# A change to a kernel

A Trainium2 kernel in raw Bass. Each change is traced through the code before it is run; then its result is given, and at the end why.

## The inputs

From the reference program:

~~~python
D_MODEL = 1024
BATCH = 1
SEQ = 256
DEPTH = 4
N_MIXERS = 3
BLOCK = 128
N_BUCKETS = 32
MAX_DISTANCE = 128
N_BIAS_CH = 16
DA_HEADS = 8
DA_QK_DIM = 64
DA_V_DIM = 2 * DA_QK_DIM
SB_HEADS = 16
SB_DIM = D_MODEL // SB_HEADS
SW_Q_HEADS = 16
SW_KV_HEADS = 4
SW_DIM = 64
SW_WINDOW = 128
D_FF = 2752
CONV_W = 3
EPS = 1e-6
NEG = -1e30
N_A = (DEPTH + 2) // 3
N_B = (DEPTH + 1) // 3
N_C = DEPTH // 3
DEPTH_2 = 1
D_MIX = D_MODEL
N_ATTN_HEADS = 8
ATTN_HEAD_DIM = 64
D_ATTN = N_ATTN_HEADS * ATTN_HEAD_DIM
D_POOL = D_MIX - D_ATTN
POOL_WINDOWS = (2, 4, 8, 16)
N_POOL_GROUPS = len(POOL_WINDOWS)
POOL_GROUP_DIM = D_POOL // N_POOL_GROUPS
D_IN = 3 * D_ATTN + D_POOL
MOBA_BLOCK = 256
MOBA_TOPK = 3
Q_CHUNK = 32
N_MEM = 256
XA_HEADS = 4
XA_HEAD_DIM = D_MODEL // XA_HEADS
D_FF_2 = 2816
MACARON_WEIGHT = 0.5
RMS_EPS = 1e-6
_drawn_inputs = setup_inputs
def setup_inputs(seed=0):
    out = dict(first_inputs(seed))
    for name, value in second_inputs(seed + 1).items():
        if name != "x":
            out[name + "_2"] = value
    return out
def setup_inputs(seed=0):
    import zlib
    import numpy as np
    out = dict(_drawn_inputs(seed))
    spreads = {}
    factors = {'sw_sinks': 4.658}
    for name, (base, spread) in spreads.items():
        noise = np.random.default_rng([zlib.crc32(name.encode()), seed]).standard_normal(out[name].shape)
        drawn = base * np.exp(spread * noise) if base else spread * noise
        out[name] = __import__('jax').numpy.asarray(drawn.astype(out[name].dtype))
    for name, factor in factors.items():
        out[name] = (out[name] * factor).astype(out[name].dtype)
    return out
~~~

## The kernel

This version passes the check below. Parts that the changes do not touch are left out, as marked.

~~~python
import math
from contextlib import ExitStack
import numpy as np
import concourse.bass as bass
from concourse import mybir
P = 128
T = 256
D = 1024
KC = D // P
QB = T // P
BW = 256
BE = KC * BW
RING = 3
DEPTH = 4
F1, F2 = 2752, 2816
NSTEP = 11
NLOOP, LSTEPS = 2, 4
PE_NLOOP, PE_LSTEPS = 3, 2
NCH = 2 * NSTEP
HD = 64
N_BUCKETS, MAX_DIST = 32, 128
NEG = -1e30
EPS = 1e-6
TW = 384
# ... lines 25 to 28 left out
G_ATTN, G_FFN, G_FINAL = 0, 4, 8
(G_FFN1_PRE, G_FFN1_POST, G_MIX_PRE, G_MIX_POST, G_XA_PRE, G_MEM, G_XA_POST, G_FFN2_PRE,
 G_FFN2_POST) = range(9, 18)
# ... lines 32 to 39 stand in the diff
    def prep(src, gain, a, r):
        out.append(dict(kind="prep", src=src, gain=gain, act=a, fill=c["fill"][a], stat=c["stat"], tree=c["tree"],
                        x=c["x"], r=r))
        c["fill"][a] += 1
        c["tree"] += 1
        c["stat"] += 1
        return c["stat"] - 1
    def lin(a, blocks, stat=None, r=0, r_of=None):
        c["roots"] += stat is not None
        out.append(dict(kind="lin", r_of=stat if r_of is None else r_of, act=a, fill=c["fill"][a] - 1, n=c["n"],
                        u=c["u"], blocks=blocks, stat=stat, r=r,
                        roots=c["roots"], x=c["x"], y=c["y"]))
        c["n"] += len(blocks)
        if blocks[0][0] == "proj":
            c["x"] += 4
        elif blocks[0][0] == "y":
            c["y"] += 4
        else:
            c["u"] += len(blocks)
    def attend(kind, a, heads, **kw):
        out.append(dict(kind=kind, act=a, fill=c["fill"][a], sg=c["sg"], kg=c["kg"], u=c["u"], heads=heads, y=c["y"],
                        stat=c["stat"], **kw))
        c["fill"][a] += 1
        if kind == "soft":
            c["sg"] += heads // 2
        if kw.get("diff") is not None:
            c["y"] += 8
# ... lines 67 to 73 stand in the diff
        c["u"] += NCH
        c["f"] += NCH
        c["hd"] += NSTEP
        c[dst] += 4
    def scale_x(src, gain, weight):
        bank = 4 if out[-1]["kind"] == "ffn" else 3
        out.append(dict(kind="post", bank=bank, src=src, gain=gain, weight=weight, stat=c["stat"], x=c["x"], y=c["y"],
                        added=c["added"]))
        c["added"] += 4 if src == "y" else 0
        c["stat"] += 1
# ... lines 84 to 124 left out
    for before, ph in zip(out, out[1:]):
# ... lines 126 to 128 left out
    for i, ph in enumerate(out):
# ... lines 130 to 134 left out
def model_kernel(nc, io, out):
    phases, total = plan()
    NBLOCKS = total["n"]
    rT_count = {n: i + 1 for i, n in enumerate(ph["n"] for ph in phases
                                               if ph["kind"] == "lin" and any(b[0] == "v" for b in ph["blocks"]))}
    ok_count = {sg: i + 1 for i, sg in enumerate(ph["sg"] for ph in phases if ph["kind"] == "soft" and not ph.get("cross"))}
    ok_count["cnt"] = 5
    tree_of = {ph["stat"]: ph["tree"] for ph in phases if ph["kind"] == "prep"}
    with ExitStack() as ctx:
        def sb(name, shape, dt=F32):
            return ctx.enter_context(nc.sbuf_tensor("sb_" + name, shape, dt))
        def sem(name):
            return ctx.enter_context(nc.semaphore(name))
        raw = sb("raw", [P, RING, BE])
        w_hi = sb("w_hi", [P, RING, BE], F32R)
        w_lo = sb("w_lo", [P, RING, BE], F32R)
# ... lines 151 to 158 left out
        bias = sb("bias", [P, 16, T])
# ... lines 160 to 175 left out
        hh = sb("hh", [P, 4, T], F32R)
        hl = sb("hl", [P, 4, T], F32R)
# ... lines 178 to 181 left out
        hid = work[:, 2560:3072].rearrange("p (c t) -> p c t", c=2)
# ... lines 183 to 187 left out
        memT = bias[:, 0:8, :]
# ... lines 189 to 194 left out
        sq = qT
# ... lines 196 to 198 left out
        inv_cnt = bias[:, 8:12, :]
        table_sb = v[0:16, 0, 0:TW]
# ... lines 201 to 207 stand in the diff
        s_first = sem("s_first")
        s_cin = sem("s_cin")
# ... lines 210 to 217 left out
        s_tab_out = sem("s_tab_out")
        s_bias_in = sem("s_bias_in")
        s_bias_ok = sem("s_bias_ok")
        s_lam = sem("s_lam")
        s_memT = sem("s_memT")
# ... lines 223 to 230 stand in the diff
        u_free = sem("u_free")
        x_ready = sem("x_ready")
        y_ready = sem("y_ready")
        y_scaled = sem("y_scaled")
# ... lines 235 to 241 stand in the diff
        r_ready = sem("r_ready")
        rT_done = sem("rT_done")
# ... lines 244 to 250 left out
        hh_ready = sem("hh_ready")
        hl_ready = sem("hl_ready")
        scores_ready = sem("scores_ready")
        biased = sem("biased")
# ... lines 255 to 287 left out
        s_out = sem("s_out")
        block = ctx.enter_context(nc.Block())
# ... lines 290 to 299 stand in the diff
            return ph["n"] + (2 * NSTEP + s0 if s0 >= NSTEP - 2 else 3 * s0 + 6)
        def turn_lag(ph):
# ... lines 302 to 306 left out
        def cols(ph, s0):
            return (ph["F"] - (NSTEP - 1) * 2 * P) // 2 if s0 == NSTEP - 1 else P
        def ffn_steps(eng, up, down):
            up(0, 0)
            up(1, 0)
            with eng.Fori(0, NLOOP) as i:
                for d in range(LSTEPS):
                    up(d + 2, LSTEPS * i)
                    down(d, LSTEPS * i)
            up(NSTEP - 1, 0)
            for s in range(NSTEP - 3, NSTEP):
                down(s, 0)
        @block.sync
        def _(sp):
            def load(a, s, dst, src):
                if a >= RING:
                    wait_block(sp, a - RING, s)
                sp.dma_start(dst, src).then_inc(raw_ready[a % RING], 16)
            def slot(a, k):
                return raw[:, a % RING, :].rearrange("p (k n) -> p k n", k=k)
            def small_loads():
                sp.wait_ge(s_rows, 2)
                sp.dma_start(gain_rows[4:8, :], io["ffn_norm"]).then_inc(s_gin, 16)
                sp.dma_start(gain_rows[8:9, :], io["final_norm"].unsqueeze(0)).then_inc(s_gin, 16)
# ... lines 331 to 345 left out
                sp.dma_start(sink[:, :], io["sw_sinks"].to_broadcast([P, 16])).then_inc(s_misc, 16)
                sp.dma_start(poolw[:, :, :], io["pool_w_2"][0].rearrange("g c d -> c g d")).then_inc(s_misc, 16)
            sp.dma_start(x_rows, io["x"][0].rearrange("(b p) d -> p b d", p=P)).then_inc(s_xin, 16)
            for ph in phases:
                if ph["kind"] == "lin":
                    for i, (_, (w, l), c0, _) in enumerate(ph["blocks"]):
                        if ph["n"] + i == RING:
                            small_loads()
                        src = io[w][l][:, c0:c0 + BW].rearrange("(k p) n -> p k n", p=P)
                        load(ph["n"] + i, 0, slot(ph["n"] + i, KC), src)
                elif ph["kind"] == "ffn":
                    def up(s0, s, ph=ph):
                        n = cols(ph, s0)
                        for part in range(2):
                            w, l, c0 = ph["up"][part]
                            b = up_block(ph, s0, part)
                            src = io[w][l][:, bass.ds(c0 + 2 * P * s0 + 2 * P * s, 2 * n)]
                            load(b, s, slot(b, KC)[:, :, 0:2 * n], src.rearrange("(k p) n -> p k n", p=P))
                    def down(s0, s, ph=ph):
                        n = cols(ph, s0)
                        w, l = ph["down"]
                        b = down_block(ph, s0)
                        src = io[w][l][bass.ds(2 * P * s0 + 2 * P * s, 2 * n), :]
                        load(b, s, slot(b, 2)[0:n, :, :], src.rearrange("(k p) n -> p k n", p=n))
                    ffn_steps(sp, up, down)
                elif ph.get("moba"):
                    moba_lo = 8 * (ph["fill"] + 1)
                elif ph.get("src") == "mem":
# ... lines 374 to 376 left out
            sp.dma_start(out[0].rearrange("(b p) d -> p b d", p=P), x_rows).then_inc(s_out, 16)
            sp.wait_ge(s_out, 16)
# ... lines 379 to 391 stand in the diff
                ins = pool.tensor_scalar(inv_cnt[:, g, :], dist, float(2 << g), None, ALU.min)
            ins.then_inc(s_bias_ok, 1)
        @block.gpsimd
        def _(pool):
            links = [0]
            def link(ins):
# ... lines 398 to 411 stand in the diff
            link(pool.memset(ident[:, :], 0.0))
            pool.affine_select(out=ident[:, :], in_=ident[:, :], compare_op=ALU.not_equal, fill=1.0, base=0,
                               pattern=[[-1, P]], channel_multiplier=1).then_inc(s_const, 1)
            pool.memset(ones[:, :], 1.0).then_inc(s_const, 1)
            link(pool.memset(upper[:, :], 1.0))
            pool.affine_select(out=upper[:, :], in_=upper[:, :], compare_op=ALU.is_ge, fill=0.0, base=0,
                               pattern=[[-1, P]], channel_multiplier=1).then_inc(s_const, 1)
            link(pool.memset(one_col[:, :], 0.0))
# ... lines 420 to 463 stand in the diff
                    if ph["n"] == 0:
                        pool.wait_ge(s_bias_in, 16)
                        mask_bias()
                elif kind == "soft":
                    for g in range(ph["heads"] // 2):
                        pool.wait_ge(rs_ready, ph["sg"] + g + 1)
                        if g >= 2:
                            pool.wait_ge(pt_done, ph["sg"] + g - 1)
# ... lines 472 to 475 left out
                elif kind == "stick":
                    for half in range(2):
# ... lines 478 to 481 left out
                        for g in range(4):
                            pool.wait_ge(a_exp, ph["kg"] + 4 * half + g + 1)
# ... lines 484 to 517 stand in the diff
            if warmed[0]:
                act.wait_ge(warm_done, warmed[0])
            warmed[0] += 1
            act.activation(warm_out[:, :], ones[:, 0:1], func).then_inc(warm_done, 1)
        def softmax_act(act, ph):
            G = ph["heads"] // 2
# ... lines 524 to 527 left out
            if ph["sg"] == 0:
# ... lines 529 to 532 left out
            def exps(g):
                sg = ph["sg"] + g
                act.wait_ge(negmax, sg + 1)
# ... lines 536 to 543 left out
            def copy_pt(g):
                sg = ph["sg"] + g
                act.wait_ge(pt_done, sg + 1)
                if g >= 2:
                    act.wait_ge(pv_done, sg - 1)
# ... lines 549 to 552 left out
            def out_hi(g):
                sg = ph["sg"] + g
                act.wait_ge(pv_done, sg + 1)
                if ph.get("diff") is not None:
                    act.activation(y[:, g, :], UB[2 + g % 2][:, 0:T], ACT.Copy).then_inc(y_ready, 1)
                    act.activation(sq[:, g, :], UB[2 + g % 2][:, 0:T], ACT.Square).then_inc(sub_sq, 1)
# ... lines 559 to 587 left out
        def stick_act(act, ph):
            a = ph["act"]
            for half in range(2):
# ... lines 591 to 603 left out
                for g in range(4):
                    t = tbuf[:, 2 * g:2 * g + 2, :]
                    act.wait_ge(t_exp, k0 + g + 1)
                    act.activation(t, t, ACT.Ln, bias=1.0).then_inc(t_ln, 1)
# ... lines 608 to 616 left out
        def _(act):
            act.dma_start(first_rows, io["attn_norm"]).then_inc(s_first, 16)
            def split(a, s=0):
                if a >= NBLOCKS:
                    return
                act.wait_ge(raw_ready[a % RING], 16 * (a // RING + 1) + 16 * s)
                if a >= RING:
                    act.wait_ge(blocks_done, a - RING + 1 + RING * s)
                act.activation(w_hi[:, a % RING, :], raw[:, a % RING, :], ACT.Copy).then_inc(hi_ready, 1)
            def root(si, bank=3, mul=1.0):
                act.wait_ge(ss_done, si + 1)
                if si >= 1:
                    act.wait_ge(r_ready, si)
# ... lines 630 to 636 left out
            def square_pair(src, i):
                act.activation(sq[:, 2 * i:2 * i + 2, :], src[:, 2 * i:2 * i + 2, :], ACT.Square).then_inc(sq_ready, 1)
            def prep_pair(ph, i):
                act.wait_ge(x_ready, ph["x"] - 4 + i + 1)
# ... lines 641 to 648 left out
            for ph in phases[1:]:
                kind = ph["kind"]
# ... lines 651 to 654 left out
                elif kind == "post":
                    warm(act, ACT.Sqrt)
                    for i in range(4):
# ... lines 658 to 660 left out
                        else:
                            act.wait_ge(x_ready, ph["x"] - 4 + i + 1)
# ... lines 663 to 683 left out
                elif kind == "ffn":
                    def up(s0, s, ph=ph):
                        b = up_block(ph, s0, 0)
                        if s0 == 0 and "ahead" not in ph:
                            split(b + 2)
                        split(b + 3, s)
                        if s0 == 0:
                            root(ph["stat"])
                        n = cols(ph, s0)
                        def newest_tap(c):
                            if ph["conv"] is None:
                                return
                            u = ph["u"] + 2 * s0 + c
                            f = ph["f"] + 2 * s0 + c
                            act.wait_ge(u_free, u + 1 + 2 * s)
                            if f >= 2:
                                act.wait_ge(hid_ready, f - 1 + 2 * s)
                            for h in range(2):
                                at = (2 * s0 + c) * 32
                                rw, rb = (ph["conv"] * 3 + 2) * 2 + h, 24 + ph["conv"] * 2 + h
                                act.activation(acc[0:n, c, h, :], us[0:n, c, h, :], ACT.Identity,
                                               scale=cw[0:n, bass.ds(at + rw + 64 * s, 1)],
                                               bias=cw[0:n, bass.ds(at + rb + 64 * s, 1)]).then_inc(conv_acc, 1)
                        newest_tap(0)
                        split(b + 4, s)
                        newest_tap(1)
                        for c in range(2):
                            f = ph["f"] + 2 * s0 + c
                            if ph["conv"] is not None:
                                act.wait_ge(conv_t0, 2 * f + 1 + 4 * s)
                                src = acc[0:n, c, 0, :]
                            else:
                                act.wait_ge(u_free, ph["u"] + 2 * s0 + c + 1 + 2 * s)
                                act.wait_ge(hid_ready, f - 1 + 2 * s)
                                src = us[0:n, c, 0, :]
                            act.activation(sil[0:n, c, :], src, ACT.Silu).then_inc(sil_ready, 1)
                        for c in range(2):
                            if c == 0 and s0 >= 2:
                                act.wait_ge(blocks_done, down_block(ph, s0 - 2) + 1 + 3 * s)
                            act.wait_ge(hid_ready, ph["f"] + 2 * s0 + c + 1 + 2 * s)
                            act.activation(hh[0:n, 2 * (s0 % 2) + c, :], hid[0:n, c, :], ACT.Copy).then_inc(hh_ready, 1)
                    def down(s0, s, ph=ph):
                        if s0 < NSTEP - 1:
                            split(down_block(ph, s0) + 3, s)
# ... lines 728 to 732 left out
        def _(pe):
# ... lines 734 to 740 left out
            def square_total(si):
                pe.wait_ge(sq_sum, tree_of[si] + 1)
                if si >= 1:
                    pe.wait_ge(sd_ready, si)
                pe.matmul(DB[3][:, 0:T], ones[:, :], sq[:, 0, :], start=True, stop=True, skip_group_check=True)\
                    .then_inc(ss_done, 1)
            def square_total_by_chunk(ph):
                pe.wait_ge(sd_ready, ph["stat"])
                for c in range(KC):
                    pe.wait_ge(sq_ready, 4 * ph["stat"] + c // 2 + 1)
# ... lines 751 to 753 left out
            def linear(ph):
# ... lines 755 to 757 left out
                for i, (typ, _, _, _) in enumerate(ph["blocks"]):
# ... lines 759 to 763 left out
                    elif i == 0:
                        pe.wait_ge(act_lo[a], 8 * (ph["fill"] + 1))
# ... lines 766 to 792 left out
            def ffn(ph):
                a = ph["act"]
                def up(s0, s):
                    n = cols(ph, s0)
                    for part in range(2):
                        b = up_block(ph, s0, part)
                        wait_block(pe, b, s)
                        wh, wl = weights(b, KC)
                        first_block = s0 == 0 and part == 0
                        order = ([(c, k) for k in range(KC) for c in range(2)] if first_block
                                 else [(c, k) for c in range(2) for k in range(KC)])
                        for c, k in order:
                            u = ph["u"] + 2 * s0 + c
                            if part == 0 and k == 0:
                                pe.wait_ge(u_free, u - 3 + 2 * s)
                            if first_block and (c, k) == (1, 0):
                                pe.wait_ge(x_ready, ph["x"] - 2)
                            if first_block and c == 0:
                                pe.wait_ge(act_hi[a], 8 * ph["fill"] + k + 1)
                                pe.wait_ge(act_lo[a], 8 * ph["fill"] + k + 1)
                            cs = slice(c * n, c * n + P)
                            ins = product(UB[u % 4][:, part * T:(part + 1) * T], wh[:, k, cs], wl[:, k, cs],
                                          a_hi[a][:, k, :], a_lo[a][:, k, :], k == 0 and part == 0, k == KC - 1)
                            if part == 1 and (c, k) == (0, KC - 1):
                                ins.then_inc(half_done, 1)
                        ins.then_inc(blocks_done, 1)
                        if s0 == 0 and part == 1:
                            square_total(ph["stat"])
                def down(s0, s):
                    n = cols(ph, s0)
                    b = down_block(ph, s0)
                    wait_block(pe, b, s)
                    wh, wl = weights(b, 2)
                    last = s0 == NSTEP - 1
                    order = ([(k, m) for i in range(4) for k in range(2) for m in (2 * i, 2 * i + 1)] if last
                             else [(k, m) for k in range(2) for m in range(KC)])
                    for k, m in order:
                        at = 2 * (s0 % 2) + k
                        if m == 0:
                            pe.wait_ge(hl_ready, ph["f"] + 2 * s0 + k + 1 + 2 * s)
                        first = first_down and s0 == 0 and k == 0 and m % 2 == 0
                        ins = product(DB[m // 2][:, (m % 2) * T:(m % 2 + 1) * T], wh[0:n, k, m * P:(m + 1) * P],
                                      wl[0:n, k, m * P:(m + 1) * P], hh[0:n, at, :], hl[0:n, at, :], first,
                                      last and k == 1)
                        if last and k == 1 and m in (1, 3, 5):
                            ins.then_inc(bank_done, 1)
                    ins.then_inc(blocks_done, 1)
# ... lines 840 to 859 left out
            def softmax(ph):
# ... lines 861 to 863 left out
                def scores(g):
                    if g == 0:
                        pe.wait_ge(u_free, ph["u"])
                    if g >= 2:
                        pe.wait_ge(biased, ph["sg"] + g - 1)
# ... lines 869 to 883 left out
                def turn(g):
                    pe.wait_ge(diag_ready, ph["sg"] + g + 1)
                    if g >= 1:
                        pe.wait_ge(pt_ready, ph["sg"] + g)
# ... lines 888 to 894 left out
                def values(g):
                    pe.wait_ge(pt_ready, ph["sg"] + g + 1)
# ... lines 897 to 899 left out
                    elif cross:
                        if g >= 1:
                            pe.wait_ge(act_lo[a], 8 * ph["fill"] + 4 * g)
                    elif g >= 2:
                        pe.wait_ge(act_lo[a], 8 * ph["fill"] + g - 1)
# ... lines 905 to 942 left out
                if ph.get("moba"):
                    pe.wait_ge(win_ok, 4)
                    pe.wait_ge(s_misc, 48)
                    pe.wait_ge(biased, ph["sg"] + G)
                    for g in range(4):
                        src = (win_a, win_b)[g % 2][:, g, :]
# ... lines 949 to 951 left out
            def stick(ph):
                a = ph["act"]
                for half in range(2):
# ... lines 955 to 984 left out
                    def values(g):
                        pe.wait_ge(a_ready, k0 + g + 1)
                        if half:
                            pe.wait_ge(act_lo[a], 8 * ph["fill"] + g + 1)
# ... lines 989 to 1016 left out
            def setup_rest():
                pe.wait_ge(s_tab_in, 32)
                pe.wait_ge(x_ready, 4)
# ... lines 1020 to 1024 left out
                for j in range(NCH):
                    at = j * P if j < NCH - 1 else (NCH - 2) * P + last
# ... lines 1027 to 1029 left out
                for c in range(KC):
                    at = NSTEP * 32 + (c % 4) * NG
# ... lines 1032 to 1053 left out
            pe.wait_ge(x_ready, total["x"])
            for c in range(KC):
                for q in range(QB):
                    at = q * D + c * P
                    ins = pe.transpose(DB[at // 512][:, at % 512:at % 512 + P], x[:, c, q * P:(q + 1) * P], ident[:, :])
            ins.then_inc(s_outT, 1)
        @block.vector
        def _(dve):
            links = [0]
            def link(ins):
                links[0] += 1
# ... lines 1065 to 1074 stand in the diff
                dve.wait_ge(r_ready, si + 1)
            def pairs(ap):
                return ap.rearrange("p (c t) -> p c t", c=2)
            def linear(ph):
                def take(i):
                    typ, _, _, j = ph["blocks"][i]
                    b, u = ph["n"] + i, ph["u"] + i
                    if typ == "v" and ("v" not in (t[0] for t in ph["blocks"][:i])):
                        if ph["n"] == 0:
                            dve.wait_ge(s_tab_out, 16)
# ... lines 1085 to 1093 left out
                    elif typ == "kdup":
                        for g in range(4):
                            for h in range(2):
                                ins = dve.tensor_tensor(kT[h * HD:(h + 1) * HD, g, :],
# ... lines 1098 to 1105 left out
                    elif typ == "proj":
                        xs = x[:, 2 * j:2 * j + 2, :]
                        dve.tensor_tensor(xs, pairs(o), xs, ALU.add).then_inc(x_ready, 1)
                    elif typ == "y":
                        dve.tensor_copy(y[:, 2 * j:2 * j + 2, :], pairs(o)).then_inc(y_ready, 1)
                for i in range(len(ph["blocks"])):
# ... lines 1112 to 1125 left out
                    if ph["blocks"][0][0] == "pool" and 2 <= i < 7:
# ... lines 1127 to 1129 left out
            def lo_pair(ph, src, i):
                a = ph["act"]
                for c in (2 * i, 2 * i + 1):
                    dve.wait_ge(act_hi[a], 8 * ph["fill"] + c + 1)
                    dve.scalar_tensor_tensor(out=a_lo[a][:, c, :], in0=src[:, c, :],
# ... lines 1135 to 1140 stand in the diff
                        dve.wait_ge(s_memT, i + 1)
# ... lines 1142 to 1147 stand in the diff
                    if i and "then" in ph:
                        lo_pair(ph["then"], x, i - 1)
                if "then" in ph:
                    lo_pair(ph["then"], x, 3)
            def post(ph):
                if "ahead" in ph:
                    split(ph["ahead"])
                invert(ph["stat"], 0)
                r = r_all[:, 0, :]
                def finish(i):
                    for c in (2 * i, 2 * i + 1):
                        g = gains[:, c, ph["gain"]:ph["gain"] + 1]
                        dst = x if ph["src"] == "x" else y
                        ins = dve.scalar_tensor_tensor(out=dst[:, c, :], in0=dst[:, c, :], scalar=g, in1=r, op0=ALU.mult,
                                                       op1=ALU.mult)
                    ins.then_inc(y_scaled if ph["src"] == "y" else x_ready, 1)
                chunk_pairs(ph, finish)
            def ffn(ph):
                def up(s0, s):
                    b = up_block(ph, s0, 0)
                    if s0 == 0 and "ahead" not in ph:
                        split(b + 2)
                    split(b + 3, s)
                    if s0 == 0:
                        invert(ph["stat"], 0)
                    n = cols(ph, s0)
                    def take(c):
                        f, u = ph["f"] + 2 * s0 + c, ph["u"] + 2 * s0 + c
                        if c == 0:
                            dve.wait_ge(half_done, ph["hd"] + s0 + 1 + s)
                        else:
                            dve.wait_ge(blocks_done, b + 2 + 3 * s)
                        if f >= 2:
                            dve.wait_ge(hid_ready, f - 1 + 2 * s)
                        dve.tensor_tensor(us[0:n, c, :, :], pairs(UB[u % 4])[0:n], both(r_all[0:n, 0, :]), ALU.mult)\
                            .then_inc(u_free, 1)
                    def older_taps(c):
                        if ph["conv"] is None:
                            return
                        f = ph["f"] + 2 * s0 + c
                        at = (2 * s0 + c) * 32
                        for tap, done in ((1, conv_t1), (0, conv_t0)):
                            sh = 2 - tap
                            for h in range(2):
                                dve.wait_ge(conv_acc if tap else conv_t1, 2 * f + h + 1 + 4 * s)
                                rw = (ph["conv"] * 3 + tap) * 2 + h
                                dve.scalar_tensor_tensor(
                                    out=acc[0:n, c, h, sh:T], in0=us[0:n, c, h, 0:T - sh],
# ... lines 1196 to 1201 stand in the diff
                    older_taps(1)
                    for c in range(2):
                        f = ph["f"] + 2 * s0 + c
                        if ph["conv"] is not None:
                            dve.wait_ge(conv_t0, 2 * f + 2 + 4 * s)
                        dve.wait_ge(sil_ready, f + 1 + 2 * s)
                        if f >= 2:
# ... lines 1209 to 1217 stand in the diff
                        dve.wait_ge(bank_done, 3 * ph["index"] + i + 1)
                    else:
                        dve.wait_ge(blocks_done, ph["n"] + 3 * NSTEP)
                    if ph["dst"] == "x":
                        xs = x[:, 2 * i:2 * i + 2, :]
                        dve.tensor_tensor(xs, pairs(DB[i]), xs, ALU.add).then_inc(x_ready, 1)
                    else:
                        dve.tensor_copy(y[:, 2 * i:2 * i + 2, :], pairs(DB[i])).then_inc(y_ready, 1)
                chunk_pairs(ph, finish)
            def softmax(ph):
                G = ph["heads"] // 2
                a = ph["act"]
# ... lines 1230 to 1232 left out
                def maxima(g):
                    sg = ph["sg"] + g
                    dve.wait_ge(scores_ready, sg + 1)
                    if g >= 4:
                        dve.wait_ge(pt_done, sg - 3)
                    S = PS[:, 2 * (g % 2):2 * (g % 2) + 2, 0:W]
                    p = prob_of(ph, g)
# ... lines 1240 to 1246 stand in the diff
                                                 in1=tab, op0=ALU.mult, op1=ALU.add).then_inc(biased, 1)
                    dve.wait_ge(biased, sg + 1)
                    small = sm_small[:, g % 2]
                    dve.tensor_reduce(small[:, 0, 0:2], p[:, :, 0:A], AX_X, ALU.max)
                    link(dve.tensor_reduce(small[:, 0, 2:4], p[:, :, A:W], AX_X, ALU.max))
                    if ph.get("sink"):
                        sk = both(sink[:, 2 * g:2 * g + 2])
                        mx = small[:, 0, :].rearrange("p (a b) -> p a b", a=2)
                        link(dve.tensor_tensor(mx, mx, sk, ALU.max))
                        dve.tensor_tensor(small[:, 4, :].rearrange("p (a b) -> p a b", a=2), sk, mx, ALU.subtract)
                    dve.tensor_scalar(small[:, 1, :], small[:, 0, :], -1.0, None, ALU.mult).then_inc(negmax, 1)
                def sums(g):
                    sg = ph["sg"] + g
                    dve.wait_ge(exp_ready, sg + 1)
                    if g >= 2:
                        dve.wait_ge(diag_ready, sg - 1)
# ... lines 1263 to 1271 left out
                def out_lo(g):
                    if cross:
                        for i in range(4):
                            c = 4 * g + i
                            dve.wait_ge(act_hi[a], 8 * ph["fill"] + c - c % 2 + 2)
                            dve.tensor_tensor(a_lo[a][:, c, :], UB[2 + i // 2][:, (i % 2) * T:(i % 2 + 1) * T],
                                              a_hi[a][:, c, :].bitcast(F32), ALU.subtract).then_inc(act_lo[a], 1)
                    elif ph.get("diff") is None:
                        dve.wait_ge(act_hi[a], 8 * ph["fill"] + g + 1)
                        dve.tensor_tensor(a_lo[a][:, g, :], UB[2 + g % 2][:, 0:T], a_hi[a][:, g, :].bitcast(F32),
                                          ALU.subtract).then_inc(act_lo[a], 1)
                if ph["sg"] == 0:
                    lambdas()
                if not cross:
                    dve.wait_ge(s_bias_ok, ok_count[ph["sg"]])
# ... lines 1287 to 1294 left out
                if ph.get("diff") is not None:
# ... lines 1296 to 1298 left out
                    def head_lo(i):
                        c = slice(2 * i, 2 * i + 2)
                        dve.wait_ge(act_hi[a], 8 * ph["fill"] + 2 * i + 2)
# ... lines 1302 to 1315 left out
                if moba:
                    for g in range(4):
                        dve.wait_ge(act_hi[a], 8 * ph["fill"] + 4 + 2 * (g // 2) + 2)
# ... lines 1319 to 1322 left out
            def window_step(i):
                if i == 0:
                    dve.wait_ge(s_bias_ok, ok_count["cnt"])
                    link(dve.reciprocal(inv_cnt, inv_cnt))
                if i < 4:
                    src, dst, sh = (pin if i == 0 else (win_b, win_a)[i % 2]), (win_a, win_b)[i % 2], 1 << i
# ... lines 1329 to 1332 left out
                for g in range(4):
                    w = (win_a, win_b)[g % 2][:, g, :]
                    link(dve.tensor_tensor(w, w, inv_cnt[:, g, :], ALU.mult))
                    dve.tensor_tensor(w, w, pin[:, g, :], ALU.subtract).then_inc(win_ok, 1)
            def stick(ph):
                a = ph["act"]
                for half in range(2):
# ... lines 1340 to 1357 left out
                    for g in range(4):
                        c = 4 * half + g
                        dve.wait_ge(act_hi[a], 8 * ph["fill"] + c + 1)
                        dve.tensor_tensor(a_lo[a][:, c, :], UB[g][:, 0:T], a_hi[a][:, c, :].bitcast(F32), ALU.subtract)\
                            .then_inc(act_lo[a], 1)
            def setup_rest():
                dve.wait_ge(s_setup_pe, 6)
                dve.tensor_copy(table_sb, DB[0][0:16, 0:TW]).then_inc(s_tab, 1)
                dve.wait_ge(s_setup_pe, 7)
                dve.tensor_copy(cw[:, :].rearrange("p (a b) -> p a b", a=2), PS[:, 1:3, 0:NSTEP * 32]).then_inc(s_conv, 1)
# ... lines 1368 to 1373 left out
                dve.tensor_reduce(lam_s[:, :].rearrange("p (a b) -> p a b", a=2), prod, AX_X, ALU.add).then_inc(s_lam, 1)
            def lambdas():
# ... lines 1376 to 1379 left out
                for j, l in enumerate((0, 3)):
                    e = lam_s[:, 2 * j:2 * j + 2]
                    link(dve.tensor_tensor(lam_fac[:, j, 1:2], e[:, 1:2], e[:, 0:1], ALU.subtract))
                    for c in (3, 1):
                        link(dve.tensor_scalar(lam_fac[:, j, c:c + 1], lam_fac[:, j, 1:2], -lambda_init(l), None, ALU.add))
# ... lines 1385 to 1391 left out
            for i in range(4):
                dve.wait_ge(s_setup_pe, i + 2)
                dve.tensor_copy(x[:, 2 * i:2 * i + 2, :], pairs(DB[i])).then_inc(x_ready, 1)
            dve.wait_ge(s_gain, 1)
            split(0)
# ... lines 1397 to 1403 stand in the diff
                dve.tensor_copy(x_rows.rearrange("p b d -> p (b d)")[:, i * 512:(i + 1) * 512], DB[i]).then_inc(s_outc, 1)
_INS = ["x", "rel_bias", "attn_norm", "ffn_norm", "w_o", "da_w_qkv", "da_lambda", "da_subln", "sb_w_qkv", "sw_w_qkv",
        "sw_sinks", "ffn_w_up", "ffn_conv_w", "ffn_conv_b", "ffn_w_down", "final_norm", "mem_2", "ffn1_pre_g_2",
        "ffn1_w_gate_2", "ffn1_w_up_2", "ffn1_w_down_2", "ffn1_post_g_2", "mix_pre_g_2", "w_in_2", "pool_w_2",
# ... lines 1408 to 1414 stand in the diff
    bucket = np.where(dist < half, dist, np.minimum(large, N_BUCKETS - 1))
    return (np.arange(N_BUCKETS)[:, None] == bucket[None, :]).astype(np.float32)
def kernel(**inputs):
# ... lines 1418 to 1421 left out
    for name in _INS + ["bucket_of_distance"]:
        a = bucket_of_distance() if name == "bucket_of_distance" else np.ascontiguousarray(inputs[name])
        arrays[f"in_{name}"] = a
        io[name] = nc.dram_tensor(f"in_{name}", a.shape, mybir.dt.from_np(a.dtype), kind="ExternalInput").ap()
    out = nc.dram_tensor("out_0", (1, T, D), F32, kind="ExternalOutput").ap()
# ... lines 1427 to 1429 left out
~~~

## The check

Each version is built for the chip and then run in the instruction-level simulator with its race detector on. The run must end, and the outputs must be finite and agree with the reference within bounds. A version can fail by a data race, a semaphore race, a deadlock, NaN or inf, wrong values, a read of memory that it has not written, or a refusal by the build. The simulator fills memory that was never written with NaN and refuses most reads of bytes that still belong to an earlier tile.

## Change 1, to the kernel above

~~~diff
--- before.py
+++ after.py
@@ -32,8 +32,6 @@
 G_POOL, G_SUBLN, NG = 18, 19, 21
 def lambda_init(layer):
     return 0.8 - 0.6 * math.exp(-0.3 * layer)
-def dve_splits(n):
-    return 2 * (n // RING) + min(n % RING, 1) + 1
 def plan():
     c = dict(n=0, u=0, f=0, stat=0, tree=0, roots=0, added=0, x=4, y=0, hd=0, sg=0, fill=[0, 0], kg=0)
     out = []
@@ -67,7 +65,7 @@
         if kind == "stick":
             c["kg"] += heads // 2
     def ffn(F, a, wup, wdown, conv, dst, stat):
-        out.append(dict(kind="ffn", index=c["hd"] // NSTEP, F=F, act=a, fill=c["fill"][a] - 1, n=c["n"], u=c["u"], f=c["f"], hd=c["hd"],
+        out.append(dict(kind="ffn", bias_used=c["sg"], index=c["hd"] // NSTEP, F=F, act=a, fill=c["fill"][a] - 1, n=c["n"], u=c["u"], f=c["f"], hd=c["hd"],
                         up=wup, down=wdown, conv=conv, dst=dst, stat=stat, x=c["x"], y=c["y"]))
         c["roots"] += 1
         c["n"] += 3 * NSTEP
@@ -201,7 +199,7 @@
         PS = ctx.enter_context(nc.psum_tensor("ps", [P, 8, 512], F32))
         DB = [PS[:, i, :] for i in range(4)]
         UB = [PS[:, 4 + i, :] for i in range(4)]
-        bias_dram = nc.dram_tensor("bias_dram", [16, P * TW], F32)
+        bias_dram = nc.dram_tensor("bias_dram", [16, TW], F32)
         s_const = sem("s_const")
         s_xin = sem("s_xin")
         s_gin = sem("s_gin")
@@ -223,8 +221,7 @@
         s_mem_ok = sem("s_mem_ok")
         raw_ready = [sem(f"raw_ready{i}") for i in range(RING)]
         hi_ready = sem("hi_ready")
-        lo_dve = sem("lo_dve")
-        lo_pool = sem("lo_pool")
+        lo_ready = sem("lo_ready")
         blocks_done = sem("blocks_done")
         half_done = sem("half_done")
         bank_done = sem("bank_done")
@@ -235,7 +232,6 @@
         act_hi = [sem(f"act_hi{i}") for i in range(2)]
         act_lo = [sem(f"act_lo{i}") for i in range(2)]
         sq_ready = sem("sq_ready")
-        sq_tree = sem("sq_tree")
         sq_sum = sem("sq_sum")
         ss_done = sem("ss_done")
         sd_ready = sem("sd_ready")
@@ -290,10 +286,7 @@
         def both(ap, n=2):
             return ap.unsqueeze(1).to_broadcast([ap.shape[0], n, ap.shape[1]])
         def wait_block(eng, a, s=0):
-            if a % RING == 2:
-                eng.wait_ge(lo_pool, a // RING + 1 + s)
-            else:
-                eng.wait_ge(lo_dve, dve_splits(a) + 2 * s)
+            eng.wait_ge(lo_ready, a + 1 + RING * s)
         def up_block(ph, s0, part):
             return ph["n"] + part + (2 * s0 if s0 < 2 else 3 * s0 - 2)
         def down_block(ph, s0):
@@ -379,13 +372,13 @@
         def make_alibi(pool, link):
             dist = y[:, 0, :]
             idx = y[:, 1, :].bitcast(mybir.dt.int32)
-            link(pool.iota(idx, pattern=[[-1, T]], base=P, channel_multiplier=1))
+            link(pool.iota(idx, pattern=[[1, T]], base=1 - P, channel_multiplier=1))
             link(pool.tensor_copy(dist, idx))
             for h in range(8):
                 ins = pool.tensor_scalar(bias[:, h, :], dist, -2.0 ** -(h + 1), None, ALU.mult)
             link(ins)
-            pool.affine_select(out=bias[:, 0:8, P:T], in_=bias[:, 0:8, P:T], compare_op=ALU.is_ge, fill=NEG, base=0,
-                               pattern=[[0, 8], [-1, P]], channel_multiplier=1).then_inc(s_bias_ok, 1)
+            pool.affine_select(out=bias[:, 0:8, 0:P], in_=bias[:, 0:8, 0:P], compare_op=ALU.is_ge, fill=NEG, base=1 - P,
+                               pattern=[[0, 8], [1, P]], channel_multiplier=1).then_inc(s_bias_ok, 1)
             link(pool.iota(idx, pattern=[[1, T]], base=1, channel_multiplier=0))
             link(pool.tensor_copy(dist, idx))
             for g in range(4):
@@ -398,14 +391,6 @@
                 links[0] += 1
                 ins.then_inc(pool_link, 1)
                 pool.wait_ge(pool_link, links[0])
-            def split(a, s=0):
-                if a % RING == 2 and a < NBLOCKS:
-                    pool.wait_ge(hi_ready, a + 1 + RING * s)
-                    pool.tensor_tensor(w_lo[:, 2, :], raw[:, 2, :], w_hi[:, 2, :].bitcast(F32), ALU.subtract)\
-                        .then_inc(lo_pool, 1)
-            def causal(ap, heads, op, fill):
-                return pool.affine_select(out=ap, in_=ap, compare_op=op, fill=fill, base=0,
-                                          pattern=[[0, heads], [-1, P]], channel_multiplier=1)
             def anticausal(ap, heads):
                 return pool.affine_select(out=ap, in_=ap, compare_op=ALU.is_gt, fill=0.0, base=0,
                                           pattern=[[0, heads], [1, P]], channel_multiplier=-1)
@@ -420,44 +405,25 @@
             pool.memset(one_col[:, 7:8], 1.0)
             pool.memset(lam_fac[:, :, :], 1.0).then_inc(s_const, 1)
             def mask_bias():
-                causal(bias[:, :, P:T], 16, ALU.is_ge, NEG).then_inc(s_bias_ok, 1)
-            def square_sum(ph):
-                si, k = ph["stat"], ph["tree"]
-                for i in range(4):
-                    pool.wait_ge(sq_ready, 4 * si + i + 1)
-                    if i >= 2:
-                        pool.wait_ge(sq_tree, 3 * k + i - 1)
-                    if i:
-                        pool.tensor_tensor(sq[:, 0:2, :], sq[:, 0:2, :], sq[:, 2 * i:2 * i + 2, :], ALU.add)\
-                            .then_inc(sq_tree, 1)
-                pool.wait_ge(sq_tree, 3 * k + 3)
-                pool.tensor_tensor(sq[:, 0, :], sq[:, 0, :], sq[:, 1, :], ALU.add).then_inc(sq_sum, 1)
+                pool.affine_select(out=bias[:, :, 0:P], in_=bias[:, :, 0:P], compare_op=ALU.is_ge, fill=NEG, base=1 - P,
+                                   pattern=[[0, 16], [1, P]], channel_multiplier=1).then_inc(s_bias_ok, 1)
             def load_bias():
-                src = bass.AP(bias_dram, 127, [[TW - 1, P], [P * TW, 16], [1, T]])
+                src = bass.AP(bias_dram, 0, [[1, P], [TW, 16], [1, T]])
                 pool.dma_start(bias[:, :, :], src).then_inc(s_bias_in, 16)
             for ph in phases:
                 kind = ph["kind"]
                 if kind == "post":
-                    if "ahead" in ph:
-                        split(ph["ahead"])
                     if ph["src"] == "y":
                         for i in range(4):
                             c = slice(2 * i, 2 * i + 2)
                             pool.wait_ge(y_scaled, ph["added"] + i + 1)
                             pool.tensor_tensor(x[:, c, :], x[:, c, :], y[:, c, :], ALU.add).then_inc(x_ready, 1)
-                elif kind == "prep":
-                    square_sum(ph)
                 elif kind == "lin":
                     for i in range(len(ph["blocks"])):
                         b = ph["n"] + i
-                        if i == 0 and "ahead" not in ph:
-                            split(b + 2)
-                        if i < len(ph["blocks"]) - 1:
-                            split(b + 3)
                         if b == 3:
                             pool.wait_ge(s_tab, 1)
-                            pool.dma_start(bias_dram[:, :].rearrange("h (q z) -> h q z", q=P),
-                                           table_sb.unsqueeze(1).to_broadcast([16, P, TW])).then_inc(s_tab_out, 16)
+                            pool.dma_start(bias_dram[:, :], table_sb).then_inc(s_tab_out, 16)
                         if b == 6:
                             pool.wait_ge(s_tab_out, 16)
                             load_bias()
@@ -484,34 +450,19 @@
                             anticausal(zbuf[:, 2 * g:2 * g + 2, 0:P], 2)
                             anticausal(zbuf[:, 2 * g:2 * g + 2, 2 * P:3 * P], 2).then_inc(a_ready, 1)
                 elif kind == "ffn":
-                    def hidden(s0, s, ph=ph):
-                        n = cols(ph, s0)
-                        for c in range(2):
-                            f = ph["f"] + 2 * s0 + c
-                            at = 2 * (s0 % 2) + c
-                            pool.wait_ge(hh_ready, f + 1 + 2 * s)
-                            pool.tensor_tensor(hl[0:n, at, :], hid[0:n, c, :], hh[0:n, at, :].bitcast(F32),
-                                               ALU.subtract).then_inc(hl_ready, 1)
-                    def up(s0, s, ph=ph):
-                        b = up_block(ph, s0, 0)
-                        if s0 == 0 and "ahead" not in ph:
-                            split(b + 2)
-                        split(b + 3, s)
-                        split(b + 4, s)
-                        hidden(s0, s)
-                    def down(s0, s, ph=ph):
-                        if s0 < NSTEP - 1:
-                            split(down_block(ph, s0) + 3, s)
-                    ffn_steps(pool, up, down)
                     if ph["conv"] == 1:
-                        pool.affine_select(out=bias[:, :, 0:P], in_=bias[:, :, 0:P], compare_op=ALU.is_gt, fill=NEG,
-                                           base=0, pattern=[[0, 16], [1, P]], channel_multiplier=-1)\
+                        pool.wait_ge(biased, ph["bias_used"])
+                        pool.affine_select(out=bias[:, :, P:T], in_=bias[:, :, P:T], compare_op=ALU.is_gt, fill=NEG,
+                                           base=P - 1, pattern=[[0, 16], [-1, P]], channel_multiplier=-1)\
                             .then_inc(s_bias_ok, 1)
                     if ph["conv"] == 2:
+                        pool.wait_ge(biased, ph["bias_used"])
                         load_bias()
                         pool.wait_ge(s_bias_in, 32)
                         mask_bias()
                     if ph["conv"] == 3:
+                        pool.wait_ge(biased, ph["bias_used"])
+                        pool.wait_ge(x_ready, ph["x"] + 4)
                         make_alibi(pool, link)
         warmed = [0]
         def warm(act, func):
@@ -1065,10 +1016,10 @@
                 ins.then_inc(dve_link, 1)
                 dve.wait_ge(dve_link, links[0])
             def split(a, s=0):
-                if a % RING != 2 and a < NBLOCKS:
+                if a < NBLOCKS:
                     dve.wait_ge(hi_ready, a + 1 + RING * s)
                     dve.tensor_tensor(w_lo[:, a % RING, :], raw[:, a % RING, :], w_hi[:, a % RING, :].bitcast(F32),
-                                      ALU.subtract).then_inc(lo_dve, 1)
+                                      ALU.subtract).then_inc(lo_ready, 1)
             def invert(si, r):
                 dve.wait_ge(sd_ready, si + 1)
                 dve.reciprocal(r_all[:, r, :], sd[:, :]).then_inc(r_ready, 1)
@@ -1135,6 +1086,11 @@
                                              scalar=gains[:, c, ph["gain"]:ph["gain"] + 1],
                                              in1=a_hi[a][:, c, :].bitcast(F32), op0=ALU.mult, op1=ALU.subtract)\
                         .then_inc(act_lo[a], 1)
+            def square_sum(ph):
+                dve.wait_ge(sq_ready, 4 * ph["stat"] + 4)
+                link(dve.tensor_tensor(sq[:, 0:4, :], sq[:, 0:4, :], sq[:, 4:8, :], ALU.add))
+                link(dve.tensor_tensor(sq[:, 0:2, :], sq[:, 0:2, :], sq[:, 2:4, :], ALU.add))
+                dve.tensor_tensor(sq[:, 0, :], sq[:, 0, :], sq[:, 1, :], ALU.add).then_inc(sq_sum, 1)
             def prep(ph):
                 if ph["src"] == "mem":
                     for i in range(4):
@@ -1142,6 +1098,7 @@
                         dve.tensor_copy(memT[:, 2 * i:2 * i + 2, :], pairs(DB[i])).then_inc(s_mem_ok, 1)
                     for i in range(4):
                         lo_pair(ph, memT, i)
+                square_sum(ph)
             def chunk_pairs(ph, finish):
                 for i in range(4):
                     finish(i)
@@ -1196,6 +1153,8 @@
                                     scalar=cw[0:n, bass.ds(at + rw + 64 * s, 1)], in1=acc[0:n, c, h, sh:T],
                                     op0=ALU.mult, op1=ALU.add).then_inc(done, 1)
                     take(0)
+                    if s0:
+                        hidden_lo(s0 - 1, s)
                     older_taps(0)
                     take(1)
                     split(b + 4, s)
@@ -1209,9 +1168,18 @@
                             dve.wait_ge(hl_ready, f - 1 + 2 * s)
                         val = acc[0:n, c, 1, :] if ph["conv"] is not None else us[0:n, c, 1, :]
                         dve.tensor_tensor(hid[0:n, c, :], sil[0:n, c, :], val, ALU.mult).then_inc(hid_ready, 1)
+                def hidden_lo(s0, s):
+                    n = cols(ph, s0)
+                    for c in range(2):
+                        at = 2 * (s0 % 2) + c
+                        dve.wait_ge(hh_ready, ph["f"] + 2 * s0 + c + 1 + 2 * s)
+                        dve.tensor_tensor(hl[0:n, at, :], hid[0:n, c, :], hh[0:n, at, :].bitcast(F32), ALU.subtract)\
+                            .then_inc(hl_ready, 1)
                 def down(s0, s):
                     if s0 < NSTEP - 1:
                         split(down_block(ph, s0) + 3, s)
+                    if s0 == NSTEP - 3:
+                        hidden_lo(NSTEP - 1, 0)
                 ffn_steps(dve, up, down)
                 def finish(i):
                     if i < 3:
@@ -1240,7 +1208,7 @@
                     if cross:
                         dve.tensor_scalar(p, S, ph["scale"], None, ALU.mult).then_inc(biased, 1)
                     else:
-                        tab = bias[:, 2 * g:2 * g + 2, :]
+                        tab = bias[:, 2 * g:2 * g + 2, ::-1]
                         dve.scalar_tensor_tensor(out=p[:, :, 0:P], in0=S[:, :, 0:P], scalar=ph["scale"],
                                                  in1=tab[:, :, P:T], op0=ALU.mult, op1=ALU.add)
                         dve.scalar_tensor_tensor(out=p[:, :, P:W], in0=S[:, :, P:W], scalar=ph["scale"],
@@ -1397,7 +1365,8 @@
             for i in range(4):
                 lo_pair(phases[0], x, i)
             split(1)
-            for ph in phases:
+            square_sum(phases[0])
+            for ph in phases[1:]:
                 {"prep": prep, "post": post, "lin": linear, "ffn": ffn, "soft": softmax, "stick": stick}[ph["kind"]](ph)
             for i in range(4):
                 dve.wait_ge(s_outT, 1)
@@ -1408,7 +1377,7 @@
         "pool_scale_2", "w_out_2", "mix_post_g_2", "xa_pre_g_2", "mem_g_2", "xa_wq_2", "xa_wkv_2", "xa_wo_2",
         "xa_post_g_2", "ffn2_pre_g_2", "ffn2_w_gate_2", "ffn2_w_up_2", "ffn2_w_down_2", "ffn2_post_g_2"]
 def bucket_of_distance():
-    dist = np.maximum(T - 1 - np.arange(TW), 0)
+    dist = np.maximum(np.arange(TW) - (P - 1), 0)
     half = N_BUCKETS // 2
     large = half + (np.log(np.maximum(dist, 1).astype(np.float32) / half) / math.log(MAX_DIST / half)
                     * (N_BUCKETS - half)).astype(np.int32)
~~~

### Trace

1. Hunks in order.
   - `dve_splits` is dropped.
   - `ffn` phases gain `bias_used=c["sg"]`.
   - `bias_dram` shrinks to [16, 384].
   - `lo_dve` and `lo_pool` become `lo_ready`, and `sq_tree` goes.
   - `wait_block` uses `a + 1 + RING * s`.
   - The alibi iota and select are mirrored. They use `y[:, 0:2]` and `bias`.
   - Pool loses `split`, `causal`, `square_sum` and the ffn steps.
   - `mask_bias`, `load_bias` and the window mask are mirrored.
   - Pool gains waits on `biased` and `x_ready`.
   - DVE splits every block, and gains `square_sum` and `hidden_lo`.
   - `tab` is read with `::-1`.
   - The DVE phase loop starts at `phases[1:]`.
   - The distance table is mirrored.

2. Bias values. The old source index is 127 + 383p + t = 384p + (127-p+t), so the distance is 255-(127-p+t) = 128+p-t. The new source index is p+t, with distance p+t-127. Reading at 255-t gives p+128-t, which is equal. The largest index is 127+255 = 382 < 384, inside the row. The table DMA moves [16, 384] from `table_sb` to a DRAM tensor of the same shape.

3. Masks.
   - Causal: `base=1 - P`, pattern +1 and channel +1 give p+t-127 >= 0 over t 0..127. Read in reverse, that is columns 128..255, the diagonal block. Columns 128..255 in memory have distance at least 1.
   - Window: column 128+j has distance p+j+1. The keep test 127-p-j > 0 means distance < 128, as before.
   - Alibi: the iota value is p+t-127, which is the distance.
   - Both halves of `p` read through `tab`, so both are reversed. The Trainium skill allows a VectorE step of -1 for its modes. Whether the slicing syntax builds cannot be read from the lines, and nothing printed refuses it.

4. Split order on `lo_ready`. Ffn-relative blocks are up0 = 0,1; up1 = 2,3; up2 = 4,5; down0 = 6; up3 = 7,8; down1 = 9. DVE issues 2 (here or ahead), 3, 4 in up0; 5, 6 in up1; 7, 8 in up2; 9 in down0; 10, 11 in up3. The sequence is consecutive. In the loop, s grows by 4 and the blocks by 12 = RING*4, matching `RING * s`. At the end, down7 = 27 splits 30, up10 (b = 28) splits 31 and 32, and down8 = 30 splits 33. Thus the count equals a+1 at each split. `hi_ready` guards the overwrite of `w_lo`, because ACT waits `blocks_done, a - RING + 1 + RING * s` first. The linear splits are partly left out (lines 1112 to 1125). The old DVE `split` already filtered a%3 inside the function, so no printed line contradicts complete calls.

5. `hidden_lo` coverage. up1 does step 0. Loop trips up2..up5 and up6..up9 do steps 1..8. up10 does step 9, and down8 does step 10 with n = 96 (or 128 for F2). hh/hl slots alternate 0,1 / 2,3, and LSTEPS = 4 keeps parity. The `hid` overwrite in up(s0) follows the read in `hidden_lo(s0-1)`, under `hl_ready, f - 1 + 2 * s`.

6. Could `hidden_lo` deadlock? In up(s0) it waits for hh(s0-1). ACT produces that after down(s0-3), and PE reaches down(s0-3) before up(s0), with hl(s0-3) already made. The `half_done` wait before it is also fed by blocks split earlier. At down8, DVE waits hi(33). ACT first makes hh(10) after down8 (block 30), then splits 33. PE's down8 needs only hl(8) and block 30, both available. DVE then makes hl(10) before PE's down10. No cycle. The `hl` slot reuse is also covered, since hh of that slot waited for the down that read both.

7. `square_sum` on DVE. It waits `sq_ready, 4 * ph["stat"] + 4`, the full count of this stat. The first two adds are linked, and the third increments `sq_sum` once per prep, matching `tree_of[si] + 1`. The dependent reads have semaphores, as the Trainium skill's VectorE page demands of a same-engine read after write. Phase 0 is handled before the loop, whose old prep call did nothing for a non-mem source.

8. Reuse of `bias`. `bias_used` at conv 1 counts layer 0's groups; at conv 2 it also counts the window layer; at conv 3 all soft groups so far. `biased` rises once per group, on the second of two DVE reads. `ok_count` waits on the reader side cover the forward direction: 1 first mask, 2 window, 3 reload, 4 alibi, 5 counts. `bias` itself is ordered both ways. The left-out lines 183 to 198 might alias further names, so nothing rests on them.

9. What else did Pool's removed work order? `make_alibi` writes and reads `y[:, 0, :]` and `y[:, 1, :]` (iota, copy, eight `tensor_scalar` of `dist`, a second iota and copy, four mins). The new `pool.wait_ge(x_ready, ph["x"] + 4)` orders it after the conv 3 ffn, so earlier users of `y` are behind it. Which later access touches `y` next?

10. After the conv 3 ffn the second model begins with ffn1, whose output is post-normed. An ffn with `dst` other than x ends with `dve.tensor_copy(y[:, 2 * i:2 * i + 2, :], pairs(DB[i]))`. For i = 0 that writes y channels 0 and 1, exactly the alibi scratch. Its waits are `bank_done` from PE, and DVE's own order.

11. Is Pool ahead of that copy through any chain? Formerly Pool had to finish `make_alibi` before its later `split` (`lo_pool`), `square_sum` and `hl_ready` work, and PE waited on those, so `bank_done` of ffn1 implied alibi done. Now `lo_ready`, `sq_sum` and `hl_ready` come from DVE, `hi_ready` and `hh_ready` from ACT, and SP's loads wait on `lo_ready`. A post that scales x gives Pool nothing. Pool's first increment that others consume after alibi is `s_bias_ok`. Its printed DVE waits are in `softmax` (non-cross) and `window_step`, both in the mixer after ffn1. `pool_link` is waited only by Pool. Nothing printed orders Pool's `y` accesses before DVE's copy of `y`.

12. Could timing hide it? Alibi starts when the x update is done, and ffn1 has 33 weight blocks before its copy, so values would most likely come out right. That is distance in time, not a semaphore edge. The Trainium skill's overview says the engines synchronize only through semaphores, and that unsynchronized concurrent access is a hazard. A detector that follows ordering edges meets the pair on every schedule.

13. Remaining places. Pool's ordinary post adds still wait `y_scaled`, and stick and soft waits keep their counts. `load_bias` at b = 6 waits `s_tab_out`, so the DRAM table is written first. The mem prep's write to `memT` comes later on DVE, after its own `s_bias_ok` waits.

14. Weighing: values, split counts and liveness close. The one open fault is the alibi scratch in `y`, unordered against the ffn1 output copy on DVE once Pool's split, sum and hidden work is gone. The forecast is a data race on `y`; the doubt is whether the detector follows ordering edges or actual overlap.

Verdict before the run: it fails with a data race (chance of passing: 38 in 100).

### Result

The version failed with a data race.

~~~text
RaceCondition: Single-core race (core 0)
WRITE(sb_y) without proper synchronization with prior op READ(sb_y) which is Pool instruction #164, but this WRITE is only synchronized with Pool instructions through #147.
Prior Instruction I-1270 :  PL TensorScalarPtr out=[dt.float32@sb_bias_set+2816:[[4096, 128], [1, 256]]] in=[dt.float32@sb_y_set:[[2048, 128], [1, 256]], 16] op0=AluOpType.min reverse0=False op1=AluOpType.bypass reverse1=False apply_transpose=False is_tensor_scalar_addr=False is_scalar_tensor_tensor=False is_tensor_tensor_scan=False negate_second_output=False  update:S[s_bias_ok]++1
Current Instruction I-20473 : DVE TensorCopy wait:S[bank_done]>=13 out=[dt.float32@sb_y_set:[[2048, 128], [1, 512]]] in=[dt.float32@ps_set:[[4096, 128], [1, 512]]]  update:S[y_ready]++1
~~~

## Trying a fix

Steps 10 and 11 found it: Pool #164, the last `min` reading `sb_y`, is unordered before DVE's copy at `bank_done` 13 (3 * 4 + 1). DVE is synchronized only through Pool #147. That `min` raises `s_bias_ok` to 5, so the copy must wait for 5.

~~~diff
--- before.py
+++ after.py
@@ -1191,4 +1191,6 @@
                         dve.tensor_tensor(xs, pairs(DB[i]), xs, ALU.add).then_inc(x_ready, 1)
                     else:
+                        if i == 0:
+                            dve.wait_ge(s_bias_ok, ok_count["cnt"])
                         dve.tensor_copy(y[:, 2 * i:2 * i + 2, :], pairs(DB[i])).then_inc(y_ready, 1)
                 chunk_pairs(ph, finish)
~~~

The last `min` follows every other alibi access of `y` on Pool, so count 5 closes the pair. Pool reaches it with only `biased` and the conv 3 `x_ready`, neither fed by this ffn, so no cycle arises. Later `y` copies of the second ffn find the count reached. The risk is a fault the early stop hid in the mixer, memory or cross-attention phases, whose lines are partly left out; it seems the smaller chance. Chance of passing: 80 in 100.

The patched version passed the check.

The pass confirms the added edge and the rest of the change in the simulator; the patched version was not run on a chip. The patch cures the fault and keeps the whole change. The forecast's "with only `biased` and the conv 3 `x_ready`" omits Pool's own `pool_link` waits, which add no cycle. Scratch in `make_alibi` that no other engine touches would be another mend.

## Why change 1 failed

A write must be ordered after earlier reads of the same bytes, and between engines that order comes only through semaphores, as step 12 notes. Before the change, Pool's later `split` and `hidden` work fed `lo_pool` and `hl_ready`, on which PE waited, so these lines were ordered. A chip gives no guarantee without such an edge, although 33 weight blocks lie between the accesses; wrong values there were not shown.

The trace in hindsight. The forecast was right. Steps 9 to 11 decided it, and they hold. Step 10's phase order rested on left-out plan lines, and the message's count for `bank_done` confirms it. Step 13's "after its own `s_bias_ok` waits" rested on that order too, since the printed `prep` waits only on `s_memT` before it writes `memT`. The result settles step 14's doubt about the detector: it follows ordering edges. The patched version's pass settles, for the simulator only, the `::-1` operand, the mirrored values, the split counts and liveness.

To carry over. When work is moved off an engine, list what the removed increments ordered besides their own data. Here, scratch borrowed in `y` was protected against DVE's later copy because later work on the same Pool queue (`split`, `square_sum`, `hidden`) fed the matmuls.
